# Trip condition for the GpSimd masking steps in the interleaved stick-breaking and band attention loop

A Trainium2 kernel in raw Bass, reviewed for correctness before it was run.

## The reference

~~~python
import jax, jax.numpy as jnp
from jax import lax
import numpy as np
D_MODEL = 1024
BATCH = 1
SEQ = 256
DEPTH = 2
CHUNK = 64
HEAD_DIM = 64
SB_HEADS = 8
CA_HEADS = 8
LEFT_CHUNKS = 8
REL_CLIP = 256
QBLOCK = 128
SB_W = SB_HEADS * HEAD_DIM
CA_W = CA_HEADS * HEAD_DIM
MIX_WIDTH = SB_W + CA_W
ML_HEADS = 4
ML_QK_DIM = 128
ML_V_DIM = D_MODEL // ML_HEADS
ML_QK_W = ML_HEADS * ML_QK_DIM
ML_V_W = ML_HEADS * ML_V_DIM
ML_IN_W = 2 * ML_QK_W + 2 * ML_V_W + 2 * ML_HEADS
CONV_K = 4
GATE_SOFTCAP = 15.0
D_FF = 2816
N_EXPERTS = 8
TOP_K = 2
D_FF_EXPERT = 3584
N_EVEN = (DEPTH + 1) // 2
N_ODD = DEPTH // 2
EPS = 1e-6
kernel_name = "chunk_causal_hybrid_sb_band_mlstm_moe"
def rmsnorm(x, g):
    xf = x.astype(jnp.float32)
    y = xf * lax.rsqrt(jnp.mean(xf * xf, axis=-1, keepdims=True) + EPS)
    return (y * g.astype(jnp.float32)).astype(x.dtype)
def split_heads(t, n_heads):
    b, s, _ = t.shape
    return t.reshape(b, s, n_heads, -1).transpose(0, 2, 1, 3)
def swiglu(x, wg, wu, wd):
    return (jax.nn.silu(x @ wg) * (x @ wu)) @ wd
def stick_breaking_attention(q, k, v):
    seq, d = q.shape[2], q.shape[3]
    scale = d ** -0.5
    outs = []
    for blk in range(seq // QBLOCK):
        q0 = blk * QBLOCK
        kend = q0 + QBLOCK
        qb = q[:, :, q0:kend].astype(jnp.float32)
        kb = k[:, :, :kend].astype(jnp.float32)
        vb = v[:, :, :kend].astype(jnp.float32)
        z = jnp.einsum('bhqd,bhkd->bhqk', qb, kb) * scale
        t_pos = q0 + jnp.arange(QBLOCK)[:, None]
        s_pos = jnp.arange(kend)[None, :]
        valid = s_pos < t_pos
        log_1mb = jnp.where(valid, jax.nn.log_sigmoid(-z), 0.0)
        between = lax.cumsum(log_1mb, axis=3, reverse=True) - log_1mb
        w = jnp.where(valid, jnp.exp(jax.nn.log_sigmoid(z) + between), 0.0)
        outs.append(jnp.einsum('bhqk,bhkd->bhqd', w, vb))
    return jnp.concatenate(outs, axis=2).astype(v.dtype)
def chunked_band_attention(q, k, v, rel_bias):
    b, h, seq, d = q.shape
    n_chunks = seq // CHUNK
    pad = LEFT_CHUNKS * CHUNK
    band = (LEFT_CHUNKS + 1) * CHUNK
    kp = jnp.pad(k, ((0, 0), (0, 0), (pad, 0), (0, 0)))
    vp = jnp.pad(v, ((0, 0), (0, 0), (pad, 0), (0, 0)))
    tq = jnp.arange(CHUNK)[:, None]
    jk = jnp.arange(band)[None, :]
    rel = tq + pad - jk
    bias = rel_bias[:, jnp.clip(rel, -REL_CLIP, REL_CLIP) + REL_CLIP].astype(jnp.float32)
    scale = d ** -0.5
    def one_chunk(c):
        qc = lax.dynamic_slice_in_dim(q, c * CHUNK, CHUNK, axis=2).astype(jnp.float32)
        kc = lax.dynamic_slice_in_dim(kp, c * CHUNK, band, axis=2).astype(jnp.float32)
        vc = lax.dynamic_slice_in_dim(vp, c * CHUNK, band, axis=2).astype(jnp.float32)
        s = jnp.einsum('bhqd,bhkd->bhqk', qc, kc) * scale + bias
        valid = jk >= pad - c * CHUNK
        p = jax.nn.softmax(jnp.where(valid, s, -jnp.inf), axis=-1)
        return jnp.einsum('bhqk,bhkd->bhqd', p, vc)
    out = lax.map(one_chunk, jnp.arange(n_chunks))
    return out.transpose(1, 2, 0, 3, 4).reshape(b, h, seq, d).astype(v.dtype)
def even_mixer(xn, w_in, rel_bias, w_out):
    b, s, _ = xn.shape
    u = xn @ w_in
    qa, ka, va, qb, kb, vb = jnp.split(
        u, [SB_W, 2 * SB_W, 3 * SB_W, 3 * SB_W + CA_W, 3 * SB_W + 2 * CA_W], axis=-1)
    oa = stick_breaking_attention(split_heads(qa, SB_HEADS), split_heads(ka, SB_HEADS),
                                  split_heads(va, SB_HEADS))
    ob = chunked_band_attention(split_heads(qb, CA_HEADS), split_heads(kb, CA_HEADS),
                                split_heads(vb, CA_HEADS), rel_bias)
    o = jnp.concatenate([oa, ob], axis=1)
    o = o.transpose(0, 2, 1, 3).reshape(b, s, MIX_WIDTH)
    return o @ w_out
def causal_depthwise_conv(x, w, bias):
    c = x.shape[-1]
    y = lax.conv_general_dilated(
        x, w.reshape(CONV_K, 1, c), window_strides=(1,), padding=[(CONV_K - 1, 0)],
        dimension_numbers=('NWC', 'WIO', 'NWC'), feature_group_count=c)
    return y + bias
def mlstm_chunk_step(carry, inp):
    c_mat, n_vec, m_prev = carry
    q, k, v, log_i, log_f = inp
    L = q.shape[2]
    causal = jnp.arange(L)[:, None] >= jnp.arange(L)[None, :]
    bcum = jnp.cumsum(log_f, axis=-1)
    dmat = jnp.where(causal, bcum[..., :, None] - bcum[..., None, :] + log_i[..., None, :], -jnp.inf)
    inter = bcum + m_prev[..., None]
    m_t = jnp.maximum(inter, jnp.max(dmat, axis=-1))
    scores = jnp.einsum('bhtd,bhsd->bhts', q, k) * jnp.exp(dmat - m_t[..., None])
    inter_scale = jnp.exp(inter - m_t)
    num = (jnp.einsum('bhts,bhsv->bhtv', scores, v)
           + inter_scale[..., None] * jnp.einsum('bhtd,bhdv->bhtv', q, c_mat))
    den = jnp.sum(scores, axis=-1) + inter_scale * jnp.einsum('bhtd,bhd->bht', q, n_vec)
    h = num / jnp.maximum(jnp.abs(den), jnp.exp(-m_t))[..., None]
    g = bcum[..., -1]
    decay_s = g[..., None] - bcum + log_i
    m_new = jnp.maximum(g + m_prev, jnp.max(decay_s, axis=-1))
    ws = jnp.exp(decay_s - m_new[..., None])
    carry_scale = jnp.exp(g + m_prev - m_new)
    c_new = carry_scale[..., None, None] * c_mat + jnp.einsum('bhs,bhsd,bhsv->bhdv', ws, k, v)
    n_new = carry_scale[..., None] * n_vec + jnp.einsum('bhs,bhsd->bhd', ws, k)
    return (c_new, n_new, m_new), h
def mlstm_mixer(xn, w_in, conv_w, conv_b, b_i, b_f, mh_g, w_out):
    b, s, _ = xn.shape
    n_chunks = s // CHUNK
    u = xn @ w_in
    qk, v, o_pre, gates = jnp.split(u, [2 * ML_QK_W, 2 * ML_QK_W + ML_V_W, 2 * ML_QK_W + 2 * ML_V_W], axis=-1)
    qk = jax.nn.silu(causal_depthwise_conv(qk, conv_w, conv_b))
    q, k = jnp.split(qk.astype(jnp.float32), 2, axis=-1)
    k = k * (ML_QK_DIM ** -0.5)
    gf = gates.astype(jnp.float32)
    i_pre = GATE_SOFTCAP * jnp.tanh((gf[..., :ML_HEADS] + b_i) / GATE_SOFTCAP)
    f_pre = GATE_SOFTCAP * jnp.tanh((gf[..., ML_HEADS:] + b_f) / GATE_SOFTCAP)
    log_i = i_pre
    log_f = jax.nn.log_sigmoid(f_pre)
    def to_chunks(t):
        return t.reshape(b, n_chunks, CHUNK, ML_HEADS, -1).transpose(1, 0, 3, 2, 4)
    def gate_chunks(t):
        return t.reshape(b, n_chunks, CHUNK, ML_HEADS).transpose(1, 0, 3, 2)
    xs = (to_chunks(q.reshape(b, s, ML_HEADS, ML_QK_DIM)),
          to_chunks(k.reshape(b, s, ML_HEADS, ML_QK_DIM)),
          to_chunks(v.astype(jnp.float32).reshape(b, s, ML_HEADS, ML_V_DIM)),
          gate_chunks(log_i), gate_chunks(log_f))
    init = (jnp.zeros((b, ML_HEADS, ML_QK_DIM, ML_V_DIM), jnp.float32),
            jnp.zeros((b, ML_HEADS, ML_QK_DIM), jnp.float32),
            jnp.zeros((b, ML_HEADS), jnp.float32))
    _, h = lax.scan(mlstm_chunk_step, init, xs)
    h = h.transpose(1, 0, 3, 2, 4).reshape(b, s, ML_HEADS, ML_V_DIM)
    h = h * lax.rsqrt(jnp.mean(h * h, axis=-1, keepdims=True) + EPS)
    h = h * mh_g.astype(jnp.float32).reshape(ML_HEADS, ML_V_DIM)
    h = (jax.nn.sigmoid(o_pre.astype(jnp.float32)) * h.reshape(b, s, ML_V_W)).astype(xn.dtype)
    return h @ w_out
def moe_swiglu(xn, w_router, wg, wu, wd):
    b, s, d = xn.shape
    xt = xn.reshape(b * s, d)
    logits = (xt @ w_router).astype(jnp.float32)
    top_val, top_idx = lax.top_k(logits, TOP_K)
    top_w = jax.nn.softmax(top_val, axis=-1)
    gate = jnp.sum(jax.nn.one_hot(top_idx, N_EXPERTS, dtype=jnp.float32) * top_w[..., None], axis=1)
    y = jnp.zeros_like(xt)
    for e in range(N_EXPERTS):
        y = y + gate[:, e:e + 1].astype(xt.dtype) * swiglu(xt, wg[e], wu[e], wd[e])
    return y.reshape(b, s, d)
def setup_inputs(seed: int = 0) -> dict:
    key = jax.random.key(seed)
    ks = jax.random.split(key, 24)
    f32 = jnp.float32
    def nrm(k, shape, fan_in):
        return jax.random.normal(k, shape, f32) * (fan_in ** -0.5)
    def gain(k, shape):
        return 1.0 + 0.02 * jax.random.normal(k, shape, f32)
    return {
        "x": jax.random.normal(ks[0], (BATCH, SEQ, D_MODEL), f32),
        "mix_norm_even": gain(ks[1], (N_EVEN, D_MODEL)),
        "w_in_attn": nrm(ks[2], (N_EVEN, D_MODEL, 3 * MIX_WIDTH), D_MODEL),
        "rel_bias": 0.2 * jax.random.normal(ks[3], (N_EVEN, CA_HEADS, 2 * REL_CLIP + 1), f32),
        "w_out_attn": nrm(ks[4], (N_EVEN, MIX_WIDTH, D_MODEL), MIX_WIDTH),
        "ffn_norm_even": gain(ks[5], (N_EVEN, D_MODEL)),
        "w_dense_gate": nrm(ks[6], (N_EVEN, D_MODEL, D_FF), D_MODEL),
        "w_dense_up": nrm(ks[7], (N_EVEN, D_MODEL, D_FF), D_MODEL),
        "w_dense_down": nrm(ks[8], (N_EVEN, D_FF, D_MODEL), D_FF),
        "mix_norm_odd": gain(ks[9], (N_ODD, D_MODEL)),
        "w_in_mlstm": nrm(ks[10], (N_ODD, D_MODEL, ML_IN_W), D_MODEL),
        "conv_w": nrm(ks[11], (N_ODD, CONV_K, 2 * ML_QK_W), CONV_K),
        "conv_b": 0.02 * jax.random.normal(ks[12], (N_ODD, 2 * ML_QK_W), f32),
        "b_igate": 0.1 * jax.random.normal(ks[13], (N_ODD, ML_HEADS), f32),
        "b_fgate": jnp.linspace(3.0, 6.0, ML_HEADS, dtype=f32)[None, :]
                   + 0.1 * jax.random.normal(ks[14], (N_ODD, ML_HEADS), f32),
        "mh_norm_g": gain(ks[15], (N_ODD, ML_V_W)),
        "w_out_mlstm": nrm(ks[16], (N_ODD, ML_V_W, D_MODEL), ML_V_W),
        "ffn_norm_odd": gain(ks[17], (N_ODD, D_MODEL)),
        "w_router": nrm(ks[18], (N_ODD, D_MODEL, N_EXPERTS), D_MODEL),
        "w_exp_gate": nrm(ks[19], (N_ODD, N_EXPERTS, D_MODEL, D_FF_EXPERT), D_MODEL),
        "w_exp_up": nrm(ks[20], (N_ODD, N_EXPERTS, D_MODEL, D_FF_EXPERT), D_MODEL),
        "w_exp_down": nrm(ks[21], (N_ODD, N_EXPERTS, D_FF_EXPERT, D_MODEL), D_FF_EXPERT),
        "final_norm_g": gain(ks[22], (D_MODEL,)),
    }
def reference(x, mix_norm_even, w_in_attn, rel_bias, w_out_attn, ffn_norm_even,
              w_dense_gate, w_dense_up, w_dense_down, mix_norm_odd, w_in_mlstm,
              conv_w, conv_b, b_igate, b_fgate, mh_norm_g, w_out_mlstm, ffn_norm_odd,
              w_router, w_exp_gate, w_exp_up, w_exp_down, final_norm_g):
    h = x
    for layer in range(DEPTH):
        j = layer // 2
        if layer % 2 == 0:
            h = h + even_mixer(rmsnorm(h, mix_norm_even[j]), w_in_attn[j], rel_bias[j], w_out_attn[j])
            h = h + swiglu(rmsnorm(h, ffn_norm_even[j]), w_dense_gate[j], w_dense_up[j], w_dense_down[j])
        else:
            h = h + mlstm_mixer(rmsnorm(h, mix_norm_odd[j]), w_in_mlstm[j], conv_w[j], conv_b[j],
                                b_igate[j], b_fgate[j], mh_norm_g[j], w_out_mlstm[j])
            h = h + moe_swiglu(rmsnorm(h, ffn_norm_odd[j]), w_router[j], w_exp_gate[j],
                               w_exp_up[j], w_exp_down[j])
    return rmsnorm(h, final_norm_g)
_drawn_inputs = setup_inputs
def setup_inputs(seed=0):
    import zlib
    import numpy as np
    out = dict(_drawn_inputs(seed))
    spreads = {}
    factors = {'b_igate': 64.0, 'mh_norm_g': 4.001, 'final_norm_g': 7.978, 'ffn_norm_odd': 2.748}
    for name, (base, spread) in spreads.items():
        noise = np.random.default_rng([zlib.crc32(name.encode()), seed]).standard_normal(out[name].shape)
        drawn = base * np.exp(spread * noise) if base else spread * noise
        out[name] = __import__('jax').numpy.asarray(drawn.astype(out[name].dtype))
    for name, factor in factors.items():
        out[name] = (out[name] * factor).astype(out[name].dtype)
    return out
~~~

## The kernel before

This version deadlocked:

~~~text
DeadlockException: Deadlock detected!
simulate(): machine quiescent with 9 timeline(s) still parked — deadlock:
  core 0 I-2418: parked on SemWait { wait: SyncWait { sync_type: semaphore, id: 132, ant_name: Some("final_in"), wait_mode: sem_ge_imm, wait_value: Some(16), wait_reg: None }, receive_overhead_ns: 11 }
  core 0 I-460: parked on SemWait { wait: SyncWait { sync_type: semaphore, id: 186, ant_name: Some("fin_ok"), wait_mode: sem_ge_imm, wait_value: Some(1), wait_reg: None }, receive_overhead_ns: 0 }
  core 0 I-5171: parked on SemWait { wait: SyncWait { sync_type: semaphore, id: 97, ant_name: Some("barrier_Pool_Activation_PE_DVE_SP_release"), wait_mode: sem_ge_imm, wait_value: Some(1), wait_reg: None }, receive_overhead_ns: 4 }
  core 0 I-5173: parked on SemWait { wait: SyncWait { sync_type: semaphore, id: 97, ant_name: Some("barrier_Pool_Activation_PE_DVE_SP_release"), wait_mode: sem_ge_imm, wait_value: Some(1), wait_reg: None }, receive_overhead_ns: 12 }
  core 0 I-559: parked on SemWait { wait: SyncWait { sync_type: semaphore, id: 139, ant_name: Some("wexp_ok"), wait_mode: sem_ge_imm, wait_value: Some(5), wait_reg: None }, receive_overhead_ns: 35 }
  core 0 I-560: parked on DeviceAcquire { device: Engine { engine: Pool, component: WAIT_STAGE }, role: OTHER, parts: DeviceParts { mask: 65535, mode: 0 } }
  core 0 I-561: parked on DeviceAcquire { device: Engine { engine: Pool, component: WAIT_STAGE }, role: OTHER, parts: DeviceParts { mask: 65535, mode: 0 } }
[cut]
~~~

Parts that the change does not touch are left out, as marked.

~~~python
from contextlib import ExitStack
import concourse.bass as bass
from concourse import mybir
ALU = mybir.AluOpType
ACT = mybir.ActivationFunctionType
AX = mybir.AxisListType
F32 = mybir.dt.float32
F32R = mybir.dt.float32r
BF16 = mybir.dt.bfloat16
I32 = mybir.dt.int32
U32 = mybir.dt.uint32
P = 128
T = 256
TT = T // P
D = 1024
KT = D // P
HD = 64
NPAIR = 4
CHUNK = 64
FF = 2816
FB = 256
NFB = FF // FB
MLH = 4
MLV = 256
REL = 256
NE = 8
FE = 3584
EB = 512
NEB = FE // EB
EPS = 1e-6
NEG = -1e30
CAP = 15.0
FAR = 1000.0
W = 2048
NRAW = 6
NSPL = 3
C_OUT = 12
C_FFN = C_OUT + 4
C_MLIN = C_FFN + 3 * NFB
C_MLOUT = C_MLIN + 12
C_EXP = C_MLOUT + 4
PER_EXP = 6 * NEB
assert PER_EXP % NRAW == 0 and NRAW % NSPL == 0
V_MIXE, V_FFNE, V_MIXO, V_FFNO, V_MH, V_CB, V_CW = 0, 8, 16, 24, 32, 40, 48
NVEC = 80
# ... lines 46 to 51 left out
def trunk(nc, x, mix_norm_even, w_in_attn, rel_bias, w_out_attn, ffn_norm_even, w_dense_gate,
# ... lines 53 to 55 left out
    with ExitStack() as ctx:
        def sb(name, shape, dt=F32):
            return ctx.enter_context(nc.sbuf_tensor(name, shape, dt))
        def sem(name):
            return ctx.enter_context(nc.semaphore(name))
# ... lines 61 to 136 left out
        ps = ctx.enter_context(nc.psum_tensor("ps", [P, 8, 512], F32))
        slots_hi, slots_lo = xt_hi[:, :, 0:P], xt_lo[:, :, 0:P]
        q_all = qk[:, :, :]
        v_attn = vrow[:, :, :, :].rearrange("p i h c -> p (i h c)")[:, 0:2 * TT * 512].rearrange(
            "p (g i c) -> p g i c", g=2, i=TT)
        ffn_hi = sb("ffn_hi", [P, 2, 2, T], F32R)
        ffn_lo = sb("ffn_lo", [P, 2, 2, T], F32R)
        exp_hi = ffn_hi[:, 0, :, :].rearrange("p m (b t) -> p (m b) t", b=2)
        exp_lo = ffn_lo[:, 0, :, :].rearrange("p m (b t) -> p (m b) t", b=2)
        dense_s = area_a[:, 0:512].rearrange("p (m t) -> p m t", m=2)
        dense_h = area_a[:, 512:1024].rearrange("p (m t) -> p m t", m=2)
        padded = q_all[:, 0:9, :].rearrange("p a t -> p (a t)")[:, 0:8 * 259].rearrange("p (a t) -> p a t", a=8)
        conv_o = area_a[:, 0:8 * T].rearrange("p (a t) -> p a t", a=8)
        osig = area_b[:, 0:TT * D].rearrange("p (i d) -> p i d", i=TT)
        raw_full = [sem(f"raw_full{i}") for i in range(NRAW)]
        hi_made, lo_made, used = sem("hi_made"), sem("lo_made"), sem("used")
        x_in, vec_in, small_in, bias_in, out_done = (sem(n) for n in (
            "x_in", "vec_in", "small_in", "bias_in", "out_done"))
        pool_step, consts, bias_ok, vec_tr, vec_ok, dve_const = (sem(n) for n in (
            "pool_step", "consts", "bias_ok", "vec_tr", "vec_ok", "dve_const"))
        squared, rooted, xn_ok, turned, gain_ok, ghi_ok, glo_ok = (sem(n) for n in (
            "squared", "rooted", "xn_ok", "turned", "gain_ok", "ghi_ok", "glo_ok"))
        h_ok = sem("h_ok")
        act_step, dve_step = sem("act_step"), sem("dve_step")
        q_out, kv_out = sem("q_out"), sem("kv_out")
        final_in = sem("final_in")
        z_done, b_done, o_done = sem("z_done"), sem("b_done"), sem("o_done")
        logs_ok, sp_ok, spm_ok, wexp_ok, w_ok = (sem(n) for n in ("logs_ok", "sp_ok", "spm_ok", "wexp_ok", "w_ok"))
        sc_ok, pexp_ok, p_ok, pt_ok, ohi_ok, olo_ok = (sem(n) for n in (
            "sc_ok", "pexp_ok", "p_ok", "pt_ok", "ohi_ok", "olo_ok"))
        d_silu, d_h, d_hi, d_lo = (sem(n) for n in ("d_silu", "d_h", "d_hi", "d_lo"))
        mevac_a, mevac_v, conv_ok, qk_ok, osig_ok = (sem(n) for n in (
            "mevac_a", "mevac_v", "conv_ok", "qk_ok", "osig_ok"))
        gate_mm, gate_d, gate_a, gate_pe = (sem(n) for n in ("gate_mm", "gate_d", "gate_a", "gate_pe"))
        s_mm, e_ok, pt2_ok, num_mm, hrow_ok, hss_ok, hroot_ok, hg_ok = (sem(n) for n in (
            "s_mm", "e_ok", "pt2_ok", "num_mm", "hrow_ok", "hss_ok", "hroot_ok", "hg_ok"))
        r_mm, r_d, r_a, rank_mm, table_ok = (sem(n) for n in ("r_mm", "r_d", "r_a", "rank_mm", "table_ok"))
        pick_ok, gathered, pickw_ok, pickw_tr, spread_ok = (sem(n) for n in (
            "pick_ok", "gathered", "pickw_ok", "pickw_tr", "spread_ok"))
        e_silu, e_h, e_tr, e_hi, e_lo, y_out, comb_mm, comb_add = (sem(n) for n in (
            "e_silu", "e_h", "e_tr", "e_hi", "e_lo", "y_out", "comb_mm", "comb_add"))
        fin_ok = sem("fin_ok")
        block = ctx.enter_context(nc.Block())
        G_EXP = 20
        def up_pos(n):
            return C_FFN + 1 if n == 0 else C_FFN + 3 * n
        def down_pos(n):
            return C_FFN + 4 + 3 * n if n < NFB - 1 else C_MLIN - 1
        def chunk_no(r, e=0, it=0):
            return C_EXP + r + e * PER_EXP + it * 6
        def raw_round(r, e=0, it=0):
            c = C_EXP + r
            return (c // NRAW + 1) * 16 + e * (PER_EXP // NRAW * 16) + it * 16
        FIRST = 4
        LAST = PER_EXP - 2
        @block.sync
        def _(sp):
            def load(c, src, shape):
                if c >= NRAW:
                    sp.wait_ge(lo_made, c - NRAW + 1)
                dst = raw[:, raw_slot(c), :].rearrange("p (a n) -> p a n", a=shape)
                sp.dma_start(dst, src).then_inc(raw_full[raw_slot(c)], 16)
            def rows(w, k0, k1, c0, c1):
                return w.rearrange("o (k p) n -> p (o k) n", p=P)[:, k0:k1, c0:c1]
            sp.dma_start(h[:, :, :], x.rearrange("o (i p) d -> p (o i) d", p=P)).then_inc(x_in, 16)
            for b in range(6):
                for a in range(2):
                    load(2 * b + a, rows(w_in_attn, 4 * a, 4 * a + 4, 512 * b, 512 * b + 512), 4)
                if b == 1:
                    sp.dma_start(bias_t[:, :, 0:P], bass.AP(
                        tensor=rel_bias.tensor, offset=REL - (P - 1),
                        ap=[[1, P], [2 * REL + 1, 8], [1, P]])).then_inc(bias_in, 16)
                    sp.dma_start(bias_t[:, :, P:384], bass.AP(
                        tensor=rel_bias.tensor, offset=REL - (P - 1),
                        ap=[[1, P], [2 * REL + 1, 8], [1, T]])).then_inc(bias_in, 16)
            for n in range(2):
                for a in range(2):
                    load(C_OUT + 2 * n + a, rows(w_out_attn, 4 * a, 4 * a + 4, 512 * n, 512 * n + 512), 4)
            def ffn_load(c, kind, n, it=None):
                if it is None:
                    if c >= NRAW:
                        sp.wait_ge(lo_made, c - NRAW + 1)
                else:
                    sp.wait_ge(lo_made, it * 6 + (c - NRAW + 1))
                if kind == "d":
                    src = w_dense_down.rearrange("o (n k p) d -> p (o n) k d", p=P, k=2)
                    src = src[:, n, :, :] if it is None else src[:, bass.ds(n, 1), :, :].rearrange(
                        "p o k d -> p (o k) d")
                    a = 2
                else:
                    w = w_dense_gate if kind == "g" else w_dense_up
                    src = w.rearrange("o (k p) (n f) -> p (o k) n f", p=P, f=FB)
                    src = src[:, :, n, :] if it is None else src[:, :, bass.ds(n, 1), :].rearrange(
                        "p k o f -> p k (o f)")
                    a = KT
                dst = raw[:, raw_slot(c), :].rearrange("p (a n) -> p a n", a=a)
                sp.dma_start(dst, src).then_inc(raw_full[raw_slot(c)], 16)
            ffn_load(C_FFN, "g", 0)
            ffn_load(C_FFN + 1, "u", 0)
            with sp.Fori(0, (NFB - 1) // 2) as it:
                for s in range(2):
                    c = C_FFN + 2 + 3 * s
                    ffn_load(c, "g", it * 2 + (1 + s), it)
                    ffn_load(c + 1, "u", it * 2 + (1 + s), it)
                    ffn_load(c + 2, "d", it * 2 + s, it)
            ffn_load(C_MLIN - 1, "d", NFB - 1)
            for b in range(6):
                for a in range(2):
                    load(C_MLIN + 2 * b + a, rows(w_in_mlstm, 4 * a, 4 * a + 4, 512 * b, 512 * b + 512), 4)
            for n in range(2):
                for a in range(2):
                    load(C_MLOUT + 2 * n + a, rows(w_out_mlstm, 4 * a, 4 * a + 4, 512 * n, 512 * n + 512), 4)
            def expert_loads(seg, expert):
                def one(r, kind, a, j, it):
                    sp.wait_ge(lo_made, chunk_no(r, seg, it) - (NRAW - 1))
                    if kind == "d":
                        src = w_exp_down.rearrange("o e (j k p) d -> p (o e) j k d", p=P, k=4)
                        src = src[:, bass.ds(expert, 1), bass.ds(j, 1), 2 * a:2 * a + 2, :].rearrange(
                            "p e j k d -> p (e j k) d")
                        n = 2
                    else:
                        w = w_exp_gate if kind == "g" else w_exp_up
                        src = w.rearrange("o e (k p) (j f) -> p (o e) k j f", p=P, f=EB)
                        src = src[:, bass.ds(expert, 1), 4 * a:4 * a + 4, bass.ds(j, 1), :].rearrange(
                            "p e k j f -> p (e k) (j f)")
                        n = 4
                    s = raw_slot(C_EXP + r)
                    sp.dma_start(raw[:, s, :].rearrange("p (a n) -> p a n", a=n), src).then_inc(raw_full[s], 16)
                for r, (kind, a) in enumerate([("g", 0), ("g", 1), ("u", 0), ("u", 1)]):
                    one(r, kind, a, 0, 0)
                with sp.Fori(0, NEB - 1) as it:
                    for k, (kind, a) in enumerate([("g", 0), ("g", 1), ("u", 0), ("u", 1)]):
                        one(FIRST + k, kind, a, it + 1, it)
                    for a in range(2):
                        one(FIRST + 4 + a, "d", a, it, it)
                for a in range(2):
                    one(LAST + a, "d", a, NEB - 1, 0)
            with sp.Fori(0, NE) as e:
                expert_loads(e, e)
            sp.wait_ge(table_ok, 1)
            n_over = sp.value_load(over_i[0:1, 3:4], min_val=0, max_val=3)
            with sp.Fori(0, 3) as j:
                with sp.If(n_over > j):
                    expert = sp.value_load(over_i[0:1, bass.ds(j, 1)], min_val=0, max_val=NE - 1)
                    expert_loads(j + NE, expert)
            for i in range(TT):
                sp.wait_ge(fin_ok, i + 1)
                sp.dma_start(out.rearrange("o (i p) d -> p (o i) d", p=P)[:, i, :],
                             xn[:, i, :]).then_inc(out_done, 16)
            sp.wait_ge(out_done, 16 * TT)
        @block.gpsimd
        def _(pool):
            n = [0]
            def done(ins):
                n[0] += 1
                ins.then_inc(pool_step, 1)
                pool.wait_ge(pool_step, n[0])
            for k, (src, r) in enumerate([(mix_norm_even, 8), (ffn_norm_even, 8), (mix_norm_odd, 8),
                                          (ffn_norm_odd, 8), (mh_norm_g, 8), (conv_b, 8)]):
                pool.dma_start(vecs[8 * k:8 * k + 8, :], src.rearrange("o (k p) -> (o k) p", p=P)).then_inc(vec_in, 16)
            pool.dma_start(vecs[V_CW:V_CW + 32, :], conv_w.rearrange("o c (k p) -> (o c k) p", p=P)).then_inc(vec_in, 16)
            done(pool.memset(ident[:, :], 0.0))
            done(pool.memset(neg_tri[:, :], -1.0))
            done(pool.memset(neg_one[:, :], -1.0))
            done(pool.memset(before[:, :], 1.0))
            done(pool.memset(ones[:, :], 1.0))
            done(pool.memset(causal[:, :], 0.0))
            done(pool.memset(head_sel[:, :, :], 0.0))
            done(pool.memset(eps_c[:, :], EPS))
            done(pool.memset(zero_b[:, :], 0.0))
            done(pool.memset(one_row[:, :], 1.0))
            done(pool.affine_select(out=ident[:, :], in_=ident[:, :], compare_op=ALU.not_equal, fill=1.0,
                                    base=0, pattern=[[-1, P]], channel_multiplier=1))
            done(pool.affine_select(out=neg_tri[:, :], in_=neg_tri[:, :], compare_op=ALU.is_ge, fill=0.0,
                                    base=0, pattern=[[-1, P]], channel_multiplier=1))
            done(pool.affine_select(out=before[:, :], in_=before[:, :], compare_op=ALU.is_gt, fill=0.0,
                                    base=0, pattern=[[1, P]], channel_multiplier=-1))
            done(pool.affine_select(out=causal[:, :], in_=causal[:, :], compare_op=ALU.is_ge, fill=NEG,
                                    base=0, pattern=[[1, P]], channel_multiplier=-1))
            done(pool.affine_select(out=head_sel[:, :, :], in_=head_sel[:, :, :], compare_op=ALU.not_equal,
                                    fill=1.0, base=0, pattern=[[-1, MLH], [0, P]], channel_multiplier=1))
            pool.iota(slot_no[:, :], pattern=[[1, P]], base=0, channel_multiplier=0,
                      allow_small_or_imprecise_dtypes=True).then_inc(consts, 1)
            pool.dma_start(gate_w[:, :, :], w_in_mlstm.rearrange("o (k p) n -> p (o k) n", p=P)[:, :, 3072:3080]).then_inc(small_in, 16)
            pool.dma_start(router_w[:, :, :], w_router.rearrange("o (k p) n -> p (o k) n", p=P)).then_inc(small_in, 16)
            pool.dma_start(gate_b[:, 0:4], bass.AP(tensor=b_igate.tensor, offset=0, ap=[[0, P], [1, 4]])).then_inc(small_in, 16)
            pool.dma_start(gate_b[:, 4:8], bass.AP(tensor=b_fgate.tensor, offset=0, ap=[[0, P], [1, 4]])).then_inc(small_in, 16)
            pool.wait_ge(bias_in, 32)
            done(pool.memset(bias_t[0:CHUNK, :, 0:CHUNK], NEG))
            pool.memset(bias_t[0:CHUNK, :, P:P + CHUNK], NEG).then_inc(bias_ok, 1)
            def diag(buf, s):
                for a in range(2):
                    v = buf[:, s, a, :]
                    for q in (0, T):
                        ins = pool.affine_select(out=v[:, q:q + P], in_=v[:, q:q + P], compare_op=ALU.is_gt,
                                                 fill=0.0, base=0, pattern=[[1, P]], channel_multiplier=-1)
                return ins
            for i in range(0, 2 * NPAIR + 2):
                if i < 2 * NPAIR and i % 2 == 0:
                    pool.wait_ge(sp_ok, i // 2 + 1)
                    diag(work, i // 2 % 2).then_inc(spm_ok, 1)
                if i >= 1 and (i - 1) % 2 == 0:
                    pool.wait_ge(wexp_ok, (i - 1) // 2 + 1)
                    diag(work2, 0).then_inc(w_ok, 1)
            pool.wait_ge(h_ok, 12)
            pool.dma_start(final_g, bass.AP(tensor=final_norm_g.tensor, offset=0,
                                            ap=[[0, P], [1, D]])).then_inc(final_in, 16)
        @block.scalar
        def _(act):
            cursor = [0]
            steps = [0]
            def hi(c):
                act.wait_ge(raw_full[raw_slot(c)], 16 * (c // NRAW + 1))
                if c >= NSPL:
                    act.wait_ge(used, c - NSPL + 1)
                act.activation(w_hi[:, split_slot(c), :], raw[:, raw_slot(c), :], ACT.Copy).then_inc(hi_made, 1)
            def hi_upto(n):
                while cursor[0] < n:
                    hi(cursor[0])
                    cursor[0] += 1
            def hi_loop(c, it, stride_chunks=6):
                act.wait_ge(raw_full[raw_slot(c)], it * 16 + 16 * (c // NRAW + 1))
                act.wait_ge(used, it * 6 + (c - NSPL + 1))
                act.activation(w_hi[:, split_slot(c), :], raw[:, raw_slot(c), :], ACT.Copy).then_inc(hi_made, 1)
            def link(ins):
                steps[0] += 1
                ins.then_inc(act_step, 1)
                act.wait_ge(act_step, steps[0])
            def norm(n):
                for i in range(TT):
                    act.activation(junk[:, i, :], h[:, i, :], ACT.Square,
                                   accum_out=sumsq[:, n, i:i + 1]).then_inc(squared, 1)
                act.wait_ge(squared, TT * (n + 1))
                act.activation(root[:, n, :], sumsq[:, n, :], ACT.Sqrt, bias=eps_c[:, 0:1],
                               scale=1.0 / D).then_inc(rooted, 1)
            def gained_hi(g, dst):
                act.wait_ge(gain_ok, g + 1)
                act.activation(dst, gained[:, g % 2, :].rearrange("p (k t) -> p k t", t=P), ACT.Copy).then_inc(ghi_ok, 1)
            def norm_hi(g0):
                for i in range(TT):
                    for b in range(2):
                        gained_hi(g0 + 2 * i + b, xt_hi[:, 4 * b:4 * b + 4, i * P:(i + 1) * P])
            act.wait_ge(vec_tr, 1)
            act.activation(vec_t[:, :], ps[:, 7, 0:NVEC], ACT.Copy).then_inc(vec_ok, 1)
            act.wait_ge(consts, 1)
            act.wait_ge(x_in, 16)
            norm(0)
            hi_upto(3)
            norm_hi(0)
            for b in range(6):
                hi_upto(min(2 * b + 4, C_OUT))
                if b in (0, 3):
                    act.wait_ge(used, 2 * b + 2)
                    act.activation(qk[:, (0, 0, 0, 8)[b]:(0, 0, 0, 8)[b] + 4, :], ps[:, 4 * (b % 2):4 * (b % 2) + 4, 0:T],
                                   ACT.Copy, scale=HD ** -0.5).then_inc(q_out, 1)
            hi_upto(C_OUT + 3)
            for i in range(2 * NPAIR + 2):
                if i < 2 * NPAIR:
                    u, z = i // 2, 2 * (i % 2)
                    if i % 2 == 0:
                        act.wait_ge(z_done, i + 1)
                        if u >= 1:
                            act.wait_ge(sp_ok, u)
                        link(act.activation(work[:, 2, :, :], ps[:, z:z + 2, 0:384], ACT.Abs))
                        link(act.activation(work[:, 2, :, :], work[:, 2, :, :], ACT.Exp, scale=-1.0))
                        act.activation(work[:, 2, :, :], work[:, 2, :, :], ACT.Ln, bias=1.0).then_inc(logs_ok, 1)
                    else:
                        act.wait_ge(sc_ok, u + 1)
                        for a in range(2):
                            for t, (c0, c1) in enumerate(((0, P), (P, 384))):
                                k = 2 * a + t
                                ins = act.activation(work2[:, 1, a, c0:c1], work2[:, 1, a, c0:c1], ACT.Exp,
                                                     bias=npeak[:, u % 2, k:k + 1],
                                                     accum_out=psum_exp[:, u % 2, k:k + 1])
                        ins.then_inc(pexp_ok, 1)
                if 1 <= i <= 2 * NPAIR and (i - 1) % 2 == 0:
                    j = i - 1
                    act.wait_ge(b_done, j + 1)
                    if j >= 2:
                        act.wait_ge(o_done, j - 1)
                    act.activation(work2[:, 0, :, :], ps[:, 0:2, 0:384], ACT.Exp).then_inc(wexp_ok, 1)
                if i >= 2:
                    j = i - 2
                    act.wait_ge(o_done, j + 1)
                    act.activation(xt_hi[:, j // 2 + 4 * (j % 2), :], ps[:, 4 + j % 2, 0:T], ACT.Copy).then_inc(ohi_ok, 1)
            hi_upto(C_FFN)
            hi_upto(C_FFN + 3)
            act.wait_ge(h_ok, 4)
            norm(1)
            norm_hi(4)
            def d_silu_step(n_par):
                act.activation(dense_s[:, :, :], ps[:, 0:2, 0:T], ACT.Silu).then_inc(d_silu, 1)
            def d_step(n, it=0, up=True, down=True, nxt=True):
                if up:
                    hi_loop(C_FFN + 2 + 3 * n + 1, it)
                act.wait_ge(used, it * 6 + up_pos(n) + 1)
                if n:
                    act.wait_ge(d_h, it * 2 + n)
                act.activation(dense_s[:, :, :], ps[:, 0:2, 0:T], ACT.Silu).then_inc(d_silu, 1)
                act.wait_ge(d_h, it * 2 + n + 1)
                if n >= 2:
                    act.wait_ge(used, it * 6 + down_pos(n - 2) + 1)
                act.activation(ffn_hi[:, n % 2, :, :], dense_h[:, :, :], ACT.Copy).then_inc(d_hi, 1)
                if down:
                    hi_loop(down_pos(n), it)
                if nxt:
                    hi_loop(C_FFN + 2 + 3 * (n + 1), it)
            d_step(0)
            d_step(1)
            d_step(2)
            with act.Fori(0, 3) as it:
                d_step(3, it)
                d_step(4, it)
            d_step(9, nxt=False)
            d_step(10, up=False, nxt=False)
            cursor[0] = C_MLIN
            hi_upto(C_MLIN + 3)
            act.wait_ge(h_ok, 8)
            norm(2)
            norm_hi(8)
            for b in range(6):
                hi_upto(min(C_MLIN + 2 * b + 4, C_MLOUT))
                if b < 2:
                    act.wait_ge(used, C_MLIN + 2 * b + 2)
                    act.activation(padded[:, 4 * b:4 * b + 4, 3:259], ps[:, 4 * (b % 2):4 * (b % 2) + 4, 0:T],
                                   ACT.Copy).then_inc(mevac_a, 1)
                elif b >= 4:
                    act.wait_ge(used, C_MLIN + 2 * b + 2)
                    act.activation(osig[:, :, 512 * (b - 4):512 * (b - 4) + 512], ps[:, 4 * (b % 2):4 * (b % 2) + 2, :],
                                   ACT.Sigmoid).then_inc(osig_ok, 1)
            hi_upto(C_MLOUT + 3)
            act.wait_ge(gate_d, 1)
            act.activation(gates[:, :, :], gates[:, :, :], ACT.Tanh).then_inc(gate_a, 1)
            for k in range(8):
                act.wait_ge(conv_ok, k + 1)
                act.activation(conv_o[:, k, :], conv_o[:, k, :], ACT.Silu, bias=vec_t[:, V_CB + k:V_CB + k + 1]).then_inc(qk_ok, 1)
            act.wait_ge(gate_a, 1)
            act.activation(gates[:, :, 4:8], gates[:, :, 4:8], ACT.Exp, scale=-CAP).then_inc(gate_a, 1)
            act.wait_ge(gate_a, 2)
            act.activation(gates[:, :, 4:8], gates[:, :, 4:8], ACT.Ln, bias=1.0).then_inc(gate_a, 1)
            act.wait_ge(gate_d, 4)
            act.activation(rows_x[:, :], rows_x[:, :], ACT.Exp).then_inc(gate_a, 1)
            for g in range(MLH):
                b = 2 * (g % 2) + 1
                act.wait_ge(s_mm, g + 1)
                act.wait_ge(gate_d, 5)
                if g >= 2:
                    act.wait_ge(pt2_ok, g - 1)
                act.activation(work2[:, g % 2, 0, 0:T], ps[:, b, 0:T], ACT.Exp, bias=cols_a[:, 0, 0, g:g + 1])
                act.activation(work2[:, g % 2, 0, T:384], ps[:, b, T:384], ACT.Exp,
                               bias=cols_a[:, 0, 1, g:g + 1]).then_inc(e_ok, 1)
            for g in range(MLH):
                act.wait_ge(hrow_ok, 2 * g + 2)
                for i in range(TT):
                    act.activation(qk[:, 2 * g + i, :], xn[:, i, g * MLV:(g + 1) * MLV], ACT.Square,
                                   accum_out=head_ss[:, 2 * g + i:2 * g + i + 1]).then_inc(hss_ok, 1)
            act.wait_ge(hss_ok, 8)
            act.activation(head_root[:, :], head_ss[:, :], ACT.Sqrt, bias=eps_c[:, 0:1], scale=1.0 / MLV).then_inc(hroot_ok, 1)
            norm_hi(12)
            hi_upto(C_EXP)
            hi_upto(C_EXP + 3)
            act.wait_ge(h_ok, 12)
            norm(3)
            norm_hi(16)
            act.wait_ge(r_d, 1)
            for i in range(TT):
                ins = act.activation(pair_e[:, i:i + 1], top8[:, i, 1:2], ACT.Exp, bias=ntop[:, i:i + 1])
            ins.then_inc(r_a, 1)
            def seg_hi(r, seg, it=0):
                c = C_EXP + r
                act.wait_ge(raw_full[raw_slot(c)], raw_round(r, seg, it))
                act.wait_ge(used, chunk_no(r, seg, it) - (NSPL - 1))
                act.activation(w_hi[:, split_slot(c), :], raw[:, raw_slot(c), :], ACT.Copy).then_inc(hi_made, 1)
            def seg_hidden_hi(blk):
                act.wait_ge(e_tr, blk + 1)
                act.activation(exp_hi, ps[:, 2, :].rearrange("p (m t) -> p m t", m=4), ACT.Copy).then_inc(e_hi, 1)
            def seg_gather_hi(g):
                for b in range(2):
                    act.wait_ge(gain_ok, g + (b + 1))
                    act.activation(slots_hi[:, 4 * b:4 * b + 4, :], gained[:, b, :].rearrange("p (k t) -> p k t", t=P),
                                   ACT.Copy).then_inc(ghi_ok, 1)
            def segment(seg, main):
                seg_hi(3, seg)
                act.wait_ge(pickw_tr, seg + 1)
                act.activation(spread[:, :, :], ps[:, 7, 0:T].rearrange("p (i t) -> p i t", i=TT), ACT.Copy).then_inc(spread_ok, 1)
                with act.Fori(0, NEB - 1) as it:
                    blk = seg * NEB + it
                    act.wait_ge(used, chunk_no(FIRST, seg, it))
                    act.wait_ge(e_h, blk + 1)
                    act.activation(g_act, ps[:, 0, :], ACT.Silu).then_inc(e_silu, 1)
                    for k in range(4):
                        seg_hi(FIRST + k, seg, it)
                    seg_hidden_hi(blk)
                    seg_hi(FIRST + 4, seg, it)
                    seg_hi(FIRST + 5, seg, it)
                act.wait_ge(used, chunk_no(LAST - 2, seg))
                act.wait_ge(e_h, seg * NEB + NEB)
                act.activation(g_act, ps[:, 0, :], ACT.Silu).then_inc(e_silu, 1)
                seg_hi(LAST, seg)
                seg_hi(LAST + 1, seg)
                seg_hidden_hi(seg * NEB + (NEB - 1))
                if main:
# ... lines 539 to 562 left out
        def _(dve):
# ... lines 564 to 628 left out
            lo_upto(C_OUT + 3)
            for i in range(2 * NPAIR + 2):
                if i < 2 * NPAIR:
                    u, z = i // 2, 2 * (i % 2)
                    if i % 2 == 0:
# ... lines 634 to 638 left out
                    else:
# ... lines 640 to 658 left out
                        ins.then_inc(p_ok, 1)
                if 1 <= i <= 2 * NPAIR and (i - 1) % 2 == 1:
                    j = i - 1
                    dve.wait_ge(b_done, j + 1)
# ... lines 663 to 903 left out
        def _(pe):
# ... lines 905 to 927 left out
            def in_proj(c0, b, turned_form):
                base = 4 * (b % 2)
                for a in range(2):
                    pe.wait_ge(lo_made, c0 + a + 1)
                    wh, wl = halves(c0 + a, 4)
                    if turned_form:
                        for m in range(4):
                            for k in range(4):
                                ins = w_still(ps[:, base + m, 0:T], wh[:, k, m * P:(m + 1) * P], wl[:, k, m * P:(m + 1) * P],
                                              xt_hi[:, 4 * a + k, :], xt_lo[:, 4 * a + k, :],
                                              a == 0 and k == 0, a == 1 and k == 3)
                    else:
                        for i in range(TT):
                            for k in range(4):
                                ins = x_still(ps[:, base + i, :], xt_hi[:, 4 * a + k, i * P:(i + 1) * P],
                                              xt_lo[:, 4 * a + k, i * P:(i + 1) * P], wh[:, k, :], wl[:, k, :],
                                              a == 0 and k == 0, a == 1 and k == 3)
                    ins.then_inc(used, 1)
            def out_proj(c0, base):
                for n in range(2):
                    for a in range(2):
# ... lines 949 to 951 left out
                        for i in range(TT):
                            for k in range(4):
                                ins = x_still(ps[:, base + 2 * n + i, :], xt_hi[:, 4 * a + k, i * P:(i + 1) * P],
                                              xt_lo[:, 4 * a + k, i * P:(i + 1) * P], wh[:, k, :], wl[:, k, :],
                                              a == 0 and k == 0, a == 1 and k == 3)
                        ins.then_inc(used, 1)
            pe.wait_ge(glo_ok, 4)
# ... lines 959 to 963 left out
            pe.wait_ge(kv_out, 4)
            for i in range(2 * NPAIR + 2):
                if i < 2 * NPAIR:
                    u, z = i // 2, 2 * (i % 2)
                    if i % 2 == 0:
# ... lines 969 to 983 left out
                    ins.then_inc(z_done, 1)
                if 1 <= i <= 2 * NPAIR:
                    j = i - 1
                    u, z = j // 2, 2 * (j % 2)
# ... lines 988 to 1001 left out
                if i >= 2:
# ... lines 1003 to 1014 left out
                    ins.then_inc(o_done, 1)
            pe.wait_ge(olo_ok, 2 * NPAIR)
            out_proj(C_OUT, 0)
            turn_rows(2, xn_ok)
# ... lines 1019 to 1030 left out
            def d_down(n, it=0, first=False, last=False):
# ... lines 1032 to 1035 left out
                for i in range(TT):
                    for m in range(2):
                        for k in range(2):
                            ins = x_still(ps[:, 4 + 2 * i + m, :], ffn_hi[:, n % 2, k, i * P:(i + 1) * P],
                                          ffn_lo[:, n % 2, k, i * P:(i + 1) * P], wh[:, k, 512 * m:512 * m + 512],
                                          wl[:, k, 512 * m:512 * m + 512], first and k == 0, last and k == 1)
                ins.then_inc(used, 1)
            d_up(0)
# ... lines 1044 to 1055 left out
            def narrow(w, c0):
                for i in range(TT):
                    for k in range(KT):
                        for x, src in enumerate((xt_hi, xt_lo)):
                            ins = pe.matmul(ps[:, 7, c0 + 8 * i:c0 + 8 * i + 8], src[:, k, i * P:(i + 1) * P].bitcast(F32),
                                            w[:, k, :], start=(k == 0 and x == 0), stop=(k == KT - 1 and x == 1))
                return ins
            narrow(gate_w, 0).then_inc(gate_mm, 1)
# ... lines 1064 to 1129 left out
            def up(r, bank, a, seg, it=0):
                pe.wait_ge(lo_made, chunk_no(r, seg, it) + 1)
                wh, wl = halves(C_EXP + r, 4)
                for k in range(4):
                    ins = x_still(ps[:, bank, :], slots_hi[:, 4 * a + k, :], slots_lo[:, 4 * a + k, :],
                                  wh[:, k, :], wl[:, k, :], a == 0 and k == 0, a == 1 and k == 3)
                ins.then_inc(used, 1)
            def turn_hidden(blk):
# ... lines 1138 to 1196 left out
_INS = ["x", "mix_norm_even", "w_in_attn", "rel_bias", "w_out_attn", "ffn_norm_even", "w_dense_gate",
# ... lines 1198 to 1200 left out
def kernel(**inputs):
# ... lines 1202 to 1207 left out
    for name in _INS:
        a = _np.ascontiguousarray(inputs[name])
        arrays[f"in_{name}_dram"] = a
        args.append(nc.dram_tensor(f"in_{name}_dram", a.shape, _mybir.dt.from_np(a.dtype), kind="ExternalInput").ap())
    args.append(nc.dram_tensor("out_dram", (1, T, D), F32, kind="ExternalOutput").ap())
# ... lines 1213 to 1216 left out
~~~

## The change

The kernel runs the two attention kinds of the even layer in one software pipeline of ten trips, with stick-breaking pairs on even units and band pairs on odd ones. GpSimd zeroes the diagonal blocks twice for each stick-breaking pair: first on the softplus tile, so that the running sum counts only valid keys, and then on the exponentiated weights. The change bounds the second masking step to the trips that have a stick-breaking unit behind them. GpSimd then goes on to load the final norm gain once the third residual update is done.

~~~diff
--- before.py
+++ after.py
@@ -334,9 +334,9 @@
             for i in range(0, 2 * NPAIR + 2):
                 if i < 2 * NPAIR and i % 2 == 0:
                     pool.wait_ge(sp_ok, i // 2 + 1)
                     diag(work, i // 2 % 2).then_inc(spm_ok, 1)
-                if i >= 1 and (i - 1) % 2 == 0:
+                if 1 <= i < 2 * NPAIR and (i - 1) % 2 == 0:
                     pool.wait_ge(wexp_ok, (i - 1) // 2 + 1)
                     diag(work2, 0).then_inc(w_ok, 1)
             pool.wait_ge(h_ok, 12)
             pool.dma_start(final_g, bass.AP(tensor=final_norm_g.tensor, offset=0,
~~~

## The check

The check is the build for the chip, then a run in the instruction-level simulator with its race detector on. The run must end, and the outputs must be finite and agree with the reference within bounds. The ways it can end:

A. it passes
B. a data race: two accesses to the same memory (SBUF, PSUM or DRAM) that nothing orders, a PSUM bank conflict among them
C. a semaphore race: a wait that different increments can meet, or an increment or clear that is not ordered with a wait and can change what the wait sees
D. deadlock or hang: instructions wait on each other for ever, whether the build finds the cycle, the simulator stops, or the run times out
E. NaN or inf turns up in an output or on the way
F. wrong values: finite, but they differ from the reference by more than the check allows
G. a read of memory that was never written or still holds another tile's data, or an access out of bounds
H. the build refuses the kernel: no space, an operand or instruction that the hardware rules do not allow, or a check of the builder such as low-precision accumulation
I. the chip stops the program with an error

## The review, before the run

**Counts on the changed loop.** `for i in range(0, 2 * NPAIR + 2)` gives i = 0..9 with NPAIR = 4.
- ScalarE raises `wexp_ok` under `1 <= i <= 2 * NPAIR and (i - 1) % 2 == 0`, so at i = 1, 3, 5, 7: four increments.
- The old Pool condition also fired at i = 9 and waited for 5. That matches the parked `wexp_ok ... wait_value: Some(5)`.
- The new `1 <= i < 2 * NPAIR` fires at 1, 3, 5, 7 and waits for 1, 2, 3, 4.
- `sp_ok` is waited on at i = 0, 2, 4, 6 for 1..4, one per pair. Pool now raises `w_ok` and `spm_ok` four times each, one per stick-breaking unit.

**Is another hang behind the first?** In the report, SP is parked on `fin_ok` >= 1, which comes after all its expert loads. One timeline waits on `final_in` >= 16, and two others have reached the closing barrier. Attention, dense FFN, mLSTM and the experts therefore already ran with four useful `w_ok` increments. What was missing is the DMA behind Pool's wait, which raises `final_in` by 16. Once it lands, the last norm can raise `fin_ok`, SP stores both row tiles, and `out_done` reaches 32. That closes the chain.

**work2[:, 0].** ScalarE writes it, Pool masks it in place after `wexp_ok`, and PE reads it. Reuse is guarded by `if j >= 2: act.wait_ge(o_done, j - 1)`. For j = 2, 4, 6 that waits for 1, 3, 5, which is the output matmul of unit j-2. Safe. Removing the fifth masking also removes a stray rewrite of this tile.

**work slots.** Slot 2 is rewritten only after `act.wait_ge(sp_ok, u)`. Slots 0 and 1 alternate through `diag(work, i // 2 % 2)`. The visible side is safe. The DVE guard on reuse is left out, but this traffic is unchanged and already ran.

**Pool ordering.** The four `affine_select` calls in `diag` touch disjoint column blocks lane by lane, and only the last one increments. No call reads partitions written by another Q7 core, so the cross-core hazard in the Trainium skill, "GPSIMD Engine Reference", does not arise.

**Masks.** Columns 0:128 and 256:384 are the two diagonal blocks. Pattern +1 with channel multiplier -1 and `is_gt` keeps t > s, which is the reference's strict mask. The band bias index 129 + p + f with reversed keys gives 256 + t - s. The NEG squares on rows 0:64, columns 0:64 and 128:192, hide the next chunk. Correct.

**PSUM.** Stick-breaking scores use banks 0 and 1, band scores 2 and 3, outputs 4 and 5. Adding the suffix sum onto z needs care with `start`, because the Trainium skill, "PSUM — Partial Sum Buffer", says a first matmul clears written-bits over the whole bank. Those lines are not shown. A mistake there would give wrong numbers that the deadlocked run never compared.

**Least trusted place.** This is the `final_g` load, which runs for the first time. `final_g` is passed without slicing, so it looks like a view of a shared buffer whose definition is left out. `pool.wait_ge(h_ok, 12)` orders the write after the mLSTM residual update, and so after the attention and mLSTM users that feed it. It does not order it against the expert phase. If the view overlaps an expert buffer, the result is a race or a spoiled gain. The deliberate choice of 12 suggests a region that is free from there on.

**Other items.** The gain source `[[0, P], [1, D]]` is a legal broadcast read, and its completion count of 16 matches the wait. Chunk semaphores for the experts use 42 chunks per expert, which is 7 rounds of 6 slots and is consistent with `raw_round`. No operand shape or dtype changes, so a new build refusal is unlikely.

Chances: A 0.70, B 0.10, C 0.02, D 0.03, E 0.02, F 0.10, G 0.02, H 0.01, I 0.00.

Forecast: A.

## The result

The version passed the check.

## Why

**The changed counts.** With NPAIR = 4 the four loops printed (Pool, ScalarE, DVE and PE) run i = 0..9.
- ScalarE raises `wexp_ok` under `if 1 <= i <= 2 * NPAIR and (i - 1) % 2 == 0:`, at i = 1, 3, 5, 7. That is four increments.
- Pool's old test, `if i >= 1 and (i - 1) % 2 == 0:`, also fired at i = 9. It then ran `pool.wait_ge(wexp_ok, (i - 1) // 2 + 1)` with the value 5.
- The new test fires at 1, 3, 5, 7 and waits for 1 to 4.

In the failed run I-559 is parked on `wexp_ok` with `wait_value: Some(5)`, and I-560 and I-561 queue behind it at Pool's wait stage.

**How one surplus wait stopped the kernel.** In Pool's code the surplus wait comes first, then `pool.wait_ge(h_ok, 12)`, then the DMA that raises `final_in` by 16. I-2418 waits for that 16. SP waits for `fin_ok` before its stores. The holder was therefore Pool, stuck on an increment that no printed line makes. The two versions differ only in the changed test: one deadlocked and the other passed, which settles the cause.

**Reuse of `work2[:, 0]`.** ScalarE writes it, Pool masks it after `wexp_ok`, and `if j >= 2: act.wait_ge(o_done, j - 1)` guards the next write. For j = 2, 4, 6 that asks for 1, 3, 5 finished outputs, which includes unit j-2. Asking for one fewer would ask for 0 at j = 2, so this wait would no longer cover unit 0 (not run). Whether the earlier wait on `b_done` would still order the rewrite depends on PE lines that are left out.

**The Pool masks.** Each `diag` makes four `affine_select` calls on disjoint columns, and only the last carries the increment. They share one queue, and each reads only the elements that it rewrites.

**The new bound has some slack.** `<= 2 * NPAIR` would select the same trips, because i = 8 fails the parity test. A bound that dropped i = 7 would leave `w_ok` at 3 and the fourth stick-breaking unit unmasked (not run).

**The `final_g` load.** Its 16 matches the wait for 16, and `h_ok` >= 12 holds it back as far as the third residual update. The pass shows that the race detector reported nothing against the load on the path that ran and that the outputs, which carry the gain, stayed within the bounds.

**Not settled.** The definition of `final_g`, the PE consumers of `w_ok` and most of DVE are left out. What keeps `final_g` apart from expert buffers therefore cannot be read here. The number of overflow segments, `n_over`, depends on the data, and the runs do not show which values were exercised.

## On a chip

The simulator pass does not show chip timing. Nothing shown ran on a chip.

## The review in hindsight

The forecast was right. The deciding step was the count of ScalarE's four `wexp_ok` increments against Pool's five old waits, matched to the parked `wait_value: Some(5)`. The second useful step was to ask whether another hang lay behind the first. The review read SP's `fin_ok` wait and the `final_in` wait as signs that the earlier phases had run and that only the final gain was missing.

It ranked the `final_g` load as the least certain place. That was reasonable: the load sat behind the surplus wait and had never run, and its buffer is defined in lines left out. The pass shows no race there.

One argument was weaker than the rest: "The deliberate choice of 12 suggests a region that is free from there on" rests on how the number looks, not on a line that shows the buffer's other users. The review did keep a chance of 0.10 each for a race and for wrong values, so the doubt was counted.

## What to carry to other kernels

When software-pipelined loops on several engines share a trip range, list the trips on which each semaphore is raised and on which it is waited for, drain trips included. A condition with a lower bound and a parity test but no upper bound can fire once too often in the drain. After a deadlock fix, follow the freed engine's queue: whatever stood behind the stuck wait runs for the first time, so check its buffers and counts anew.
